# A change to a kernel

A Trainium2 kernel in raw Bass. Each change is traced through the code before it is run; then its result is given, and at the end why.

## The inputs

From the reference program:

~~~python
D_MODEL = 1024
BATCH = 1
SEQ = 256
DEPTH = 1
HEAD_DIM = 64
MOBA_HEADS = 8
DSA_HEADS = 8
N_HEADS = MOBA_HEADS + DSA_HEADS
MIX_WIDTH = N_HEADS * HEAD_DIM
MOBA_WIDTH = MOBA_HEADS * HEAD_DIM
DSA_WIDTH = DSA_HEADS * HEAD_DIM
MOBA_BLOCK = 256
MOBA_TOPK = 3
IDX_HEADS = 4
IDX_DIM = 64
DSA_TOPK_MAX = 256
N_BUCKETS = 32
MAX_DISTANCE = 4096
PEER_HEADS = 8
PEER_NKEYS = 128
PEER_EXPERTS = PEER_NKEYS * PEER_NKEYS
PEER_DKEY = 256
PEER_TOPK = 16
Q_CHUNK = 128
T_CHUNK = 128
EPS = 1e-6
PROJ_SIZES = (MOBA_WIDTH, MOBA_WIDTH, MOBA_WIDTH, DSA_WIDTH, DSA_WIDTH, DSA_WIDTH,
              IDX_HEADS * IDX_DIM, IDX_DIM, IDX_HEADS)
PROJ_WIDTH = 3 * MOBA_WIDTH + 3 * DSA_WIDTH + IDX_HEADS * IDX_DIM + IDX_DIM + IDX_HEADS
DEPTH_2 = 2
N_MIXERS = 2
ROPE_THETA = 10000.0
NORM_EPS = 1e-6
Q_BLOCK = 128
NSA_Q_HEADS = D_MODEL // HEAD_DIM
NSA_KV_HEADS = 4
NSA_GROUP = NSA_Q_HEADS // NSA_KV_HEADS
CMP_BLOCK = 32
CMP_STRIDE = 16
CMP_HIDDEN = 4 * HEAD_DIM
SEL_BLOCK = 64
def setup_inputs(seed=0):
    out = dict(first_inputs(seed))
    for name, value in second_inputs(seed + 1).items():
        if name != "x":
            out[name + "_2"] = value
    return out
def setup_inputs(seed=0):
    import zlib
    import numpy as np
    out = dict(_drawn_inputs(seed))
    spreads = {}
    factors = {'norm_attn': 7.068,
     'norm_ffn': 6.368,
     'norm_final': 7.559,
     'nsa_phi_b1_2': 44.17,
     'nsa_phi_b2_2': 41.144,
     'swa_sinks_2': 12.721,
     'ada_b_2': 3.611,
     'norm_g_2': 2.931,
     'nsa_cmp_pe_2': 4.271}
    for name, (base, spread) in spreads.items():
        noise = np.random.default_rng([zlib.crc32(name.encode()), seed]).standard_normal(out[name].shape)
        drawn = base * np.exp(spread * noise) if base else spread * noise
        out[name] = __import__('jax').numpy.asarray(drawn.astype(out[name].dtype))
    for name, factor in factors.items():
        out[name] = (out[name] * factor).astype(out[name].dtype)
    return out
~~~

## The kernel

This version passes the check below. Parts that the changes do not touch are left out, as marked.

~~~python
from contextlib import ExitStack
import numpy as np
import concourse.bass as bass
from concourse import mybir
F32 = mybir.dt.float32
BF16 = mybir.dt.bfloat16
I32 = mybir.dt.int32
U32 = mybir.dt.uint32
ALU = mybir.AluOpType
ACT = mybir.ActivationFunctionType
AX = mybir.AxisListType.X
P = 128
D = 1024
DB = D // P
T = 256
# ... lines 16 to 20 left out
SLOTS = 8
PEER_HEADS, NKEYS, TOPK = 8, 128, 16
# ... lines 23 to 36 left out
FIRST_CHUNK = {}
CHUNKS = 0
# ... lines 39 to 41 left out
SH1, SC1, G1, SH2, SC2, G2 = range(6)
ADA_VECS = 18
ADA_CHUNKS = ADA_VECS * DB
# ... lines 45 to 89 left out
A_P = 14848
A_PT = 16896
A_REL = 18944
A_SCORE = 19968
A_WIK = 21504
A_E = 22048
A_TAB = 22816
A_R = 22832
# ... lines 98 to 103 stand in the diff
A_EQ = 24576
A_VALS = 24064
A_IDXF = 23808
A_SMALL = 22528
SMALL_BLOCK = A_SMALL // T
ROPES2 = ([(m, "r", 0) for m in (0, 1, *range(4, 12))] + [(m, "k", par) for m in range(12, 16) for par in range(2)])
# ... lines 110 to 138 left out
def two_blocks(nc, a):
    ctx = ExitStack()
    with ctx:
        def sb(name, shape, dt=F32):
            return ctx.enter_context(nc.sbuf_tensor(name, shape, dt))
# ... lines 144 to 147 left out
        S = Sem()
        arena = sb("arena", [P, NKEYS * T])
        ring = sb("ring", [P, SLOTS, D])
        ada_ring = sb("ada_ring", [P, 2, D])
        ada_acc = sb("ada_acc", [P, D])
        X = sb("X", [P, TT, D])
        HT = sb("HT", [P, DB, T])
# ... lines 155 to 161 left out
        csilu = sb("csilu", [P, 2, DB])
        ctmp = sb("ctmp", [P, 2, DB])
        ada_b = sb("ada_b", [P, ADA_VECS, DB])
        norms = sb("norms", [P, 10, DB])
        mod = sb("mod", [P, ADA_VECS, DB])
        scl = sb("scl", [P, 6, DB])
        gate = sb("gate", [P, 4, DB])
        iw = sb("iw", [P, 2, 4])
        negmax = sb("negmax", [P, 2, 4])
        sums = sb("sums", [P, 2, 4])
        rsum = sb("rsum", [P, 2, 4])
# ... lines 173 to 179 stand in the diff
        ident = const[:, C_IDENT:C_IDENT + P]
        ones = const[:, C_ONES:C_ONES + P]
        iota = const[:, C_IOTA:C_IOTA + P]
        iota16 = const[:, C_IOTA16:C_IOTA16 + 16]
        rot = const[:, C_ROT:C_ROT + P]
        flip = const[:, C_FLIP:C_FLIP + P]
        def A(first, *shape):
            n = int(np.prod(shape))
            v = arena[:, first:first + n]
            if len(shape) == 2:
                return v.rearrange("p (a b) -> p a b", a=shape[0])
            if len(shape) == 3:
                return v.rearrange("p (a b c) -> p a b c", a=shape[0], b=shape[1])
            if len(shape) == 4:
                return v.rearrange("p (a b c d) -> p a b c d", a=shape[0], b=shape[1], c=shape[2])
            return v
        XN = A(A_XN, TT, D)
        QK = A(A_QK, 18, T)
        V1 = A(A_V, TT, D)
# ... lines 199 to 201 left out
        PR = A(A_P, 2, 4, T)
        PT = A(A_PT, 2, 4, 2, P)
        REL = A(A_REL, 4, T)
        SCORE = A(A_SCORE, 2, T)
        WIK = A(A_WIK, DB, 68)
# ... lines 207 to 212 stand in the diff
        COS, SIN = A(A_COS, T), A(A_SIN, T)
        Q2 = A(A_Q, DB, T)
        RAW = A(A_RAW, 3, T)
        KD = A(A_KD, 8, T)
        KC, VC = A(A_KC, 2, T), A(A_VC, 2, T)
# ... lines 218 to 227 left out
        def plan(kinds, unit0, step0):
            steps, unit = [], unit0
            for g in range(4):
                for t in range(TT):
                    ks = kinds(g)
                    for n, kind in enumerate(ks):
                        steps.append(dict(kind=kind, unit=unit, t=t, g=g, n=step0 + len(steps),
                                          first=n == 0, last=n == len(ks) - 1))
                    unit += 1
            return steps
# ... lines 238 to 240 left out
        def width(s):
            return N_CMP if s["kind"] == "cmp" else P * (s["t"] + 1)
        chunk = FIRST_CHUNK
        OUTS = {}
        n_out = 0
        for name, n in [("qk1", 18), ("out1", 8), ("wq", 16), ("u", NKEYS), ("nsa", 16), ("out2", 8),
# ... lines 247 to 252 left out
        block = ctx.enter_context(nc.Block())
        @block.sync
        def _(sp):
            sp.dma_start(cvec[:], a["cvec"]).then_inc(S["c_loaded"], 16)
            sp.dma_start(X[:], a["x"].rearrange("a (t p) d -> p (a t) d", p=P)).then_inc(S["x_loaded"], 16)
            sp.dma_start(const[:], a["const"][:, 0:C_CMP]).then_inc(S["const_loaded"], 16)
            for dst, src in [(ada_b[:], a["ada_b"]), (norms[:], a["norms"])]:
                sp.dma_start(dst, src).then_inc(S["vecs_loaded"], 16)
            sp.dma_start(valid[:], a["const"][:, C_VALID:C_VALID + 4]).then_inc(S["vecs_loaded"], 16)
# ... lines 262 to 292 stand in the diff
                pe.wait_ge(S[f"slot{c % SLOTS}"], more + 16 * (c // SLOTS + 1))
            def chunk_blocks(c, out, rhs, start=True, stop=True, more=0):
                arrived(c, more)
                w = ring[:, c % SLOTS, :]
                for k in range(DB):
                    m = pe.matmul(out, w[:, k * P:(k + 1) * P], rhs(k), start=start and k == 0,
                                  stop=stop and k == DB - 1)
                m.then_inc(S["chunk_used"], 1)
            def out_bank(n, more=None):
                if more is None:
                    if n >= 2:
                        pe.wait_ge(S["out_taken"], n - 1)
                else:
                    pe.wait_ge(S["out_taken"], more + (n - 1))
                return banks[:, 6 + n % 2, 0:T]
            def product(name, n, rhs, chunks_each=1, at=0, out0=0, between=lambda m: None):
                for m in range(n):
                    out = out_bank(OUTS[name] + out0 + m)
                    for q in range(chunks_each):
                        chunk_blocks(chunk[name] + at + m * chunks_each + q, out,
                                     lambda k: rhs(q * DB + k), q == 0, q == chunks_each - 1)
                    between(m)
            def h_rhs(k):
                return HT[:, k, :]
# ... lines 317 to 326 left out
            def ada_columns(v, acc, more=None):
                if more is None:
                    pe.wait_ge(S["ada_used"], ada_done(v))
                    if v:
                        pe.wait_ge(S["mod_ready"], v)
                else:
                    pe.wait_ge(S["ada_used"], more * DB + ada_done(v))
                    pe.wait_ge(S["mod_ready"], more + v)
                for b in range(DB):
                    m = pe.matmul(banks[:, 5, b:b + 1], acc[:, b * P:(b + 1) * P], ones[:, 0:1],
                                  start=True, stop=True)
                m.then_inc(S["ada_summed"], 1)
            def deep(name, chunks, cols, per=1):
                for c in range(chunks):
# ... lines 341 to 349 left out
                    m.then_inc(S["chunk_used"], 1)
            def scores(s, keys, queries):
                n, t, g, kind = s["n"], s["t"], s["g"], s["kind"]
# ... lines 353 to 355 left out
                for j in range(4):
# ... lines 357 to 364 left out
                    if kind in ("sel", "win"):
                        m = pe.matmul(o, ident_b[:], mask_b[:, 0, T - w:T], start=False, stop=True)
                    if kind == "swa":
                        m = pe.matmul(o, ident_b[:], mask_b[:, 1, T - w:T], start=False, stop=True)
                    if kind == "cmp":
# ... lines 370 to 383 left out
            def values(s, vals):
                n, t, g, w, u = s["n"], s["t"], s["g"], width(s), s["unit"]
                pe.wait_ge(S["pt_by_act"], n + 1)
                pe.wait_ge(S["pt_by_dve"], n + 1)
                if s["first"] and u >= 2:
                    pe.wait_ge(S["att_taken"], u - 1)
                kts = -(-w // P)
                for j in range(4):
                    for kt in range(kts):
                        ww = min(P, w - kt * P)
                        m = pe.matmul(banks[half[j % 2], 6 + u % 2, (j // 2) * P:(j // 2 + 1) * P],
                                      vals(s, 4 * g + j, kt)[0:ww], PT[0:ww, n % 2, j, kt, :],
                                      start=s["first"] and j < 2 and kt == 0, stop=s["last"] and kt == kts - 1,
                                      skip_group_check=True)
                m.then_inc(S["values_done"], 1)
            def attention(steps, keys, queries, vals):
                scores(steps[0], keys, queries)
                for i, s in enumerate(steps):
# ... lines 402 to 408 stand in the diff
                        m = pe.transpose(banks[:, 2 * t + b // 4, (b % 4) * P:(b % 4 + 1) * P],
                                         HT[:, b, tile[t]], ident)
                    m.then_inc(S["y_back"], 1)
                if block2:
                    for t in range(TT):
# ... lines 414 to 421 left out
            ada_columns(0, ACC1[:, 0, :])
            ada_columns(1, ACC1[:, 1, :])
# ... lines 424 to 426 left out
            for t in range(TT):
                for k in range(DB):
                    m = pe.matmul(banks[:, 4, t * P:t * P + 68], HT[:, k, tile[t]], WIK[:, k, :],
                                  start=k == 0, stop=k == DB - 1)
            m.then_inc(S["ik_ready"], 1)
            product("qk1", 18, h_rhs)
# ... lines 433 to 446 left out
            deep("v1", 8, D)
            pe.wait_ge(S["v1_taken"], 2)
            for v in range(2, 6):
                ada_columns(v, ACC1[:, v, :])
            pe.wait_ge(S["mod_ready"], 6)
# ... lines 452 to 462 left out
            product("wq", 16, h_rhs)
            pe.wait_ge(S["out_taken"], OUTS["wq"] + 16)
            for t in range(TT):
                for hp in range(16):
                    if t == 0 and hp % 8 == 0:
                        arrived(chunk["subkeys"] + hp // 8)
                    if t == 1 and hp % 4 == 0:
                        pe.wait_ge(S["sk_taken"], hp // 4 + 1)
                    m = pe.matmul(banks[:, hp // 4, (hp % 4) * P:(hp % 4 + 1) * P], QP[:, hp, tile[t]],
                                  ring[:, (chunk["subkeys"] + hp // 8) % SLOTS, (hp % 8) * P:(hp % 8 + 1) * P],
                                  start=True, stop=True)
                    if t == 1 and hp % 8 == 7:
                        m.then_inc(S["chunk_used"], 1)
# ... lines 476 to 495 stand in the diff
                gates(s, s, True)
            with pe.Fori(1, T // 8) as r:
                for s in range(2):
                    gates(s, r * 2 + s)
            pe.wait_ge(S["gates_used"], T // 4)
            v0 = chunk["v"]
            def experts(c, j, first, last, more=0):
                arrived(c, more)
                for b in range(DB):
                    m = pe.matmul(banks[:, b // 2, (b % 2) * T:(b % 2 + 1) * T], ring[:, c % SLOTS, b * P:(b + 1) * P],
                                  j, start=first and b % 2 == 0, stop=last, skip_group_check=True)
# ... lines 507 to 516 stand in the diff
            back_transpose(1, False)
            def rope(units, u0, raw0, more):
                for i, (raw, kind, par) in enumerate(units):
                    u = u0 + i
                    pe.wait_ge(S["out_taken"], raw0 + raw + 1)
                    if u >= 4:
                        pe.wait_ge(S["rope_done"], u - 3)
                    x = RAW[:, raw % 3, :]
                    if kind == "k":
# ... lines 526 to 532 left out
            def roped_product(name, n, units, u0, at=0):
# ... lines 534 to 536 left out
                def between(m):
                    for i, u in by.get(m - 1, []):
                        rope([u], u0 + i, OUTS[name], 0)
                product(name, n, h_rhs, between=between)
                for m in (n - 1,):
                    for i, u in by.get(m, []):
                        rope([u], u0 + i, OUTS[name], 0)
            def mlp(name, norm):
                norm_transpose(norm)
                c0, o0 = chunk["up" + name], OUTS["up" + name]
                with pe.Fori(0, 4) as r:
                    for s in range(SLOTS):
                        out = out_bank(o0 + s, r * SLOTS)
                        chunk_blocks(c0 + s, out, h_rhs, more=r * 16)
                pe.wait_ge(S["hidden_ready"], 32 * (int(name) - 1))
                c0, o0 = chunk["down" + name], OUTS["down" + name]
                with pe.Fori(0, 4) as r:
                    for i in range(2):
                        out = out_bank(o0 + i, r * 2)
                        for q in range(4):
                            chunk_blocks(c0 + 4 * i + q, out, lambda k: HIDDEN[:, q * DB + k, :], q == 0, q == 3,
                                         more=r * 16)
# ... lines 559 to 570 left out
            for kv in range(2):
# ... lines 572 to 577 left out
                for q in range(4):
# ... lines 579 to 589 left out
                    m.then_inc(S["chunk_used"], 1)
# ... lines 591 to 630 left out
            m.then_inc(S["chunk_used"], 1)
# ... lines 632 to 642 left out
        def _(act):
            def square_sums(n, tiles=range(TT)):
# ... lines 645 to 648 left out
                act.activation(small[:, 16 + 2 * n:18 + 2 * n], small[:, 2 * n:2 * n + 2], ACT.Sqrt, scale=1.0 / D,
                               bias=epsc[:]).then_inc(S["rms_ready"], 1)
            def norm(n, k):
# ... lines 652 to 654 left out
                layer, kind = divmod(n, 2)
                act.wait_ge(S["scl_ready"], n + 1)
                for b in (0, 1, 4, 5):
                    act.wait_ge(S["xt_ready"], DB // 2 * n + b // 2 + 1)
                    v = 6 * layer + (SH2 if kind else SH1)
                    act.activation(HT[:, b, :], banks[:, b // 2, (b % 2) * T:(b % 2 + 1) * T], ACT.Identity,
                                   scale=scl[:, n, b:b + 1], bias=mod[:, v, b:b + 1]).then_inc(S["ht_by_act"], 1)
            def take(name, n, dst, func=ACT.Copy, scale=lambda m: 1.0, each=1):
                for m in range(n):
                    act.wait_ge(S["chunk_used"], chunk[name] + each * (m + 1))
                    o = OUTS[name] + m
                    act.activation(dst(m), banks[:, 6 + o % 2, 0:T], func, scale=scale(m)).then_inc(S["out_taken"], 1)
            def exps(s):
# ... lines 668 to 671 left out
                for j in range(4):
                    m = act.activation(PR[:, n % 2, j, 0:w], banks[:, 2 * (n % 2) + j % 2, (j // 2) * T:(j // 2) * T + w],
                                       ACT.Exp, bias=negmax[:, n % 2, j:j + 1], accum_out=sums[:, n % 2, j:j + 1])
                if s["kind"] == "swa":
# ... lines 676 to 687 left out
            def take_values(s, Y):
                n, u = s["n"], s["unit"]
                act.wait_ge(S["values_done"], n + 1)
                act.activation(Y[:, 2 * s["g"]:2 * s["g"] + 2, tile[s["t"]]],
                               banks[:, 6 + u % 2, 0:T].rearrange("p (j c) -> p j c", j=2), ACT.Copy)\
                    .then_inc(S["att_taken"], 1)
            def attention(steps, Y):
                exps(steps[0])
                for i, s in enumerate(steps):
# ... lines 697 to 704 stand in the diff
            act.wait_ge(S["x_loaded"], 16)
            act.wait_ge(S["eps_ready"], 1)
            norm(0, 0)
            act.wait_ge(S["rows_taken"], 1)
            act.dma_start(bias_rows.ap(), A(A_R, ROW_COLS)[0:16, :]).then_inc(S["rows_stored"], 16)
# ... lines 710 to 714 left out
            act.activation(small[:, 42:44], small[:, 40:42], ACT.Sqrt, scale=1.0 / 64, bias=epsc[:]).then_inc(S["ik_rms"], 1)
            act.wait_ge(S["rows_stored"], 16)
            shifted = bass.AP(tensor=bias_rows, offset=0, ap=[[1, P], [ROW_COLS, 16], [1, T]])
            act.dma_start(BIAS, shifted).then_inc(S["bias_loaded"], 16)
            take("qk1", 18, lambda m: QK[:, m, :], scale=lambda m: 0.125 if m < 4 or 8 <= m < 12 else 1.0)
# ... lines 720 to 723 left out
            act.activation(rel[:, :, :, 0:P], banks[:, 0:2, :].rearrange("p a (h c) -> p h a c", h=2)[:, :, :, 0:P], ACT.Relu)\
# ... lines 725 to 727 left out
            act.activation(rel, banks[:, 2:4, :].rearrange("p a (h c) -> p h a c", h=2), ACT.Relu)\
                .then_inc(S["index_taken"], 1)
            act.wait_ge(S["chunk_used"], chunk["v1"] + 8)
# ... lines 731 to 735 left out
            take("out1", 8, lambda m: HT[:, m, :], ACT.Identity, lambda m: mod[:, G1, m:m + 1])
            norm(1, 1)
            take("wq", 16, lambda m: QP[:, m, :])
            for t in range(TT):
                for q in range(4):
                    if t and q % 2:
                        act.wait_ge(S["chunk_used"], chunk["subkeys"] + q // 2 + 1)
# ... lines 743 to 746 left out
            def experts(first, last):
                c0, o0 = chunk["u"], OUTS["u"]
                with act.Fori(first, last) as r:
                    for s in range(SLOTS):
                        act.wait_ge(S["chunk_used"], r * SLOTS + (c0 + s + 1))
                        act.activation(GA[:, bass.ds(r * SLOTS + s, 1), :].rearrange("p o t -> p (o t)"),
                                       banks[:, 6 + (o0 + s) % 2, 0:T], ACT.Gelu).then_inc(S["out_taken"], 1)
            rounds = [0, 3, 5, SMALL_BLOCK // SLOTS]
            for t in range(TT):
                experts(rounds[t], rounds[t + 1])
                act.wait_ge(S["top_shifted"], t + 1)
                top = A(A_SMALL + 512 + t * P, P)
                act.activation(top, top, ACT.Exp).then_inc(S["top_exp"], 1)
# ... lines 760 to 765 stand in the diff
                               scale=mod[:, G2, b:b + 1]).then_inc(S["peer_taken"], 1)
            act.wait_ge(S["y_back"], 2 * TT)
            act.dma_start(A(A_POS, T).bitcast(I32), a["pos"].to_broadcast([P, T])).then_inc(S["pos_loaded"], 16)
            act.dma_start(A(A_NF, D), a["norm_final"].to_broadcast([P, D])).then_inc(S["nf_loaded"], 16)
            act.dma_start(WG, a["wg"]).then_inc(S["wg_loaded"], 16)
            act.dma_start(A(A_SINK, 16), a["sinks"].to_broadcast([P, 16])).then_inc(S["sink_loaded"], 16)
            for dst, src in [(A(A_W2, 2, 2, HD), a["w2"]), (A(A_W2D, 2, 2, HD)[:, :, 0, :], a["w2"][:, 0, :, :]),
                             (A(A_W2D, 2, 2, HD)[:, :, 1, :], a["w2"][:, 0, :, :]), (A(A_PE, 2, 16), a["pe"]),
                             (A(A_B1, 4), a["b1"]), (A(A_B2K, 1), a["b2k"]), (A(A_B2V, HD)[0:1, :], a["b2v"])]:
                act.dma_start(dst, src).then_inc(S["phi_loaded"], 16)
# ... lines 776 to 780 left out
            act.wait_ge(S["branch_gate_ready"], 4)
            norm(2, 3)
            last_unit = {}
            for i, (raw, kind, par) in enumerate(ROPES2):
                last_unit[raw] = i
            for m in range(16):
                act.wait_ge(S["chunk_used"], chunk["nsa"] + m + 1)
                o = OUTS["nsa"] + m
                if m in (2, 3):
                    dst, scale = VC[:, m - 2, :], 1.0
                else:
                    dst, scale = RAW[:, m % 3, :], 0.125 if 4 <= m < 12 else 1.0
                    if m >= 3 and m - 3 in last_unit:
                        act.wait_ge(S["rope_done"], last_unit[m - 3] + 1)
                act.activation(dst, banks[:, 6 + o % 2, 0:T], ACT.Copy, scale=scale).then_inc(S["out_taken"], 1)
                if m == 5:
                    act.wait_ge(S["rope_done"], 2)
                    for kv, src in ((0, KC), (1, VC)):
                        if kv:
                            act.wait_ge(S["out_taken"], OUTS["nsa"] + 4)
                        for par in range(2):
                            for shift in range(2):
                                act.dma_start(Z[half[shift], kv, par::2, 0:T - 1], src[half[par], :, shift:shift + T - 1])\
# ... lines 804 to 807 left out
            act.wait_ge(S["chunk_used"], chunk["nsa_v"] + 4)
            for t in range(TT):
                act.activation(VV[:, t, :], banks[:, t, :], ACT.Copy).then_inc(S["vv_taken"], 1)
            for kv in range(2):
                act.wait_ge(S["pe_taken"], kv + 1)
                for mm in range(2):
                    act.activation(HID[:, 2 * kv + mm, :], banks[:, 2 + mm, 0:60], ACT.Gelu_apprx_tanh,
                                   bias=small[:, 48 + 2 * kv + mm:49 + 2 * kv + mm]).then_inc(S["hid_ready"], 1)
            act.wait_ge(S["cmp_ready"], 1)
            act.activation(A(A_KCC, 60), banks[:, 4, 0:60], ACT.Identity, bias=A(A_B2K, 1)).then_inc(S["cmp_taken"], 1)
            act.activation(A(A_VCC, T)[0:N_CMP, :], banks[0:N_CMP, 5, 0:T], ACT.Copy).then_inc(S["cmp_taken"], 1)
            attention(att2, Y2)
            def branch_out(name, k, each):
                for m in range(DB):
                    act.wait_ge(S["chunk_used"], chunk[name] + each * (m + 1))
# ... lines 823 to 829 left out
            def hidden(name):
                c0, o0, base = chunk["up" + name], OUTS["up" + name], 32 * (int(name) - 2)
                def take_relu(s, n, first=False):
                    act.wait_ge(S["chunk_used"], n + (c0 + s + 1))
                    if not first:
                        act.wait_ge(S["hidden_ready"], n + (base + s - 1))
                    act.activation(RELU[:, s, :], banks[:, 6 + (o0 + s) % 2, 0:T], ACT.Relu).then_inc(S["out_taken"], 1)
                for s in range(2):
                    take_relu(s, 0, True)
                with act.Fori(1, 16) as r:
# ... lines 840 to 847 left out
            for i, (raw, kind, par) in enumerate(ROPES3):
                last_unit[raw] = ROPE2 + i
            for m in range(9):
                act.wait_ge(S["chunk_used"], chunk["swa"] + m + 1)
# ... lines 852 to 854 left out
                act.activation(RAW[:, m % 3, :], banks[:, 6 + o % 2, 0:T], ACT.Copy, scale=0.125 if m else 1.0)\
                    .then_inc(S["out_taken"], 1)
            act.wait_ge(S["chunk_used"], chunk["swa"] + 10)
# ... lines 858 to 864 left out
        @block.vector
        def _(dve):
            links = [0]
            def link(ins):
                links[0] += 1
                ins.then_inc(S["dve_link"], 1)
                dve.wait_ge(S["dve_link"], links[0])
            def ada(v, acc, layer, more=None):
# ... lines 873 to 885 stand in the diff
                        m = dve.tensor_scalar(acc, w, x, None, ALU.mult)
                    m.then_inc(S["ada_used"], 1)
            def mod_column(v):
                dve.wait_ge(S["ada_summed"], v + 1)
                dve.tensor_tensor(mod[:, v, :], banks[:, 5, 0:DB], ada_b[:, v, :], ALU.add).then_inc(S["mod_ready"], 1)
            def scale_column(n, norm_row):
                layer, kind = divmod(n, 2)
                v = 6 * layer + (SC2 if kind else SC1)
                dve.scalar_tensor_tensor(out=scl[:, n, :], in0=mod[:, v, :], scalar=1.0, in1=norms[:, norm_row, :],
                                         op0=ALU.add, op1=ALU.mult).then_inc(S["scl_ready"], 1)
# ... lines 896 to 898 left out
            def norm(n, k):
                normalise(k)
                for t in range(TT):
                    dve.tensor_scalar(XN[:, t, :], X[:, t, :], small[:, 32 + t:33 + t], None, ALU.mult)\
                        .then_inc(S["xn_ready"], 1)
            def shift_banks(n):
                layer, kind = divmod(n, 2)
                v = 6 * layer + (SH2 if kind else SH1)
                dve.wait_ge(S["scl_ready"], n + 1)
                for b in (2, 3, 6, 7):
                    dve.wait_ge(S["xt_ready"], DB // 2 * n + b // 2 + 1)
                    dve.tensor_scalar(HT[:, b, :], banks[:, b // 2, (b % 2) * T:(b % 2 + 1) * T], scl[:, n, b:b + 1],
                                      mod[:, v, b:b + 1], ALU.mult, ALU.add).then_inc(S["ht_by_dve"], 1)
            def maxima(s):
                n, w = s["n"], width(s)
                dve.wait_ge(S["scores_ready"], n + 1)
                src = banks[:, 2 * (n % 2):2 * (n % 2) + 2, :].rearrange("p a (h c) -> p h a c", h=2)[:, :, :, 0:w]
                if s["kind"] != "swa":
                    dve.tensor_reduce(negmax[:, n % 2, :], src, AX, ALU.max, negate=True).then_inc(S["negmax_ready"], 1)
                    return
                sink = A(A_SINK, 16)[:, 4 * s["g"]:4 * s["g"] + 4]
                link(dve.tensor_reduce(dsink[:, n % 2, :], src, AX, ALU.max))
                link(dve.tensor_tensor(dsink[:, n % 2, :], dsink[:, n % 2, :], sink, ALU.max))
                link(dve.tensor_scalar(negmax[:, n % 2, :], dsink[:, n % 2, :], -1.0, None, ALU.mult))
                dve.tensor_tensor(dsink[:, n % 2, :], sink, dsink[:, n % 2, :], ALU.subtract).then_inc(S["negmax_ready"], 1)
            def scale_probs(s):
                n, w, kind = s["n"], width(s), s["kind"]
# ... lines 926 to 964 left out
            dve.wait_ge(S["mod_ready"], 2)
# ... lines 966 to 968 left out
            dve.tensor_tensor(A(A_R, ROW_COLS)[0:16, :], banks[0:16, 4, 0:ROW_COLS],
                              A(A_E, 2 * ROW_COLS)[0:16, ROW_COLS:2 * ROW_COLS], ALU.add).then_inc(S["rows_taken"], 1)
# ... lines 971 to 981 left out
            for t in range(TT):
                src = banks[:, 4, t * P:t * P + 64]
# ... lines 984 to 990 left out
            for t in range(TT):
# ... lines 992 to 1007 left out
                dve.tensor_scalar(sel_b[:, t, 0:w], sc, PICKED / 2, NEG, ALU.is_gt, ALU.mult).then_inc(S["sel_ready"], 1)
            for v in range(2, 6):
                mod_column(v)
            dve.wait_ge(S["mod_ready"], 6)
# ... lines 1012 to 1014 left out
            def residual1(k):
                for t in range(TT):
                    dve.wait_ge(S["y_back"], TT * k + t + 1)
                    y = banks[:, 2 * t:2 * t + 2, :].rearrange("p a b -> p (a b)")
                    dve.tensor_tensor(X[:, t, :], X[:, t, :], y, ALU.add).then_inc(S["x_ready"], 1)
# ... lines 1020 to 1022 left out
            vals, idxf = A(A_VALS, 16, 16), A(A_IDXF, 16, 16)
# ... lines 1024 to 1030 left out
            def top16(src, val, ind):
                link(dve.max(val[:, 0:8], src))
                dve.max_index(ind[:, 0:8], val[:, 0:8], src)
                link(dve.match_replace(src, val[:, 0:8], src, PICKED))
                link(dve.max(val[:, 8:16], src))
                return dve.max_index(ind[:, 8:16], val[:, 8:16], src)
            for t in range(TT):
                dve.wait_ge(S["sk_taken"], 4 * (t + 1))
                for hp in range(16):
                    m = top16(SK[:, t, hp, :], vals[:, hp, :], idx[:, hp, :])
                link(m)
                link(dve.tensor_copy(idxf, idx))
                hv = vals.rearrange("p (h two) k -> p h two k", two=2)
                hi = idxf.rearrange("p (h two) k -> p h two k", two=2)
                link(dve.tensor_tensor(cand, hv[:, :, 0, :].unsqueeze(3).to_broadcast([P, 8, 16, 16]),
                                       hv[:, :, 1, :].unsqueeze(2).to_broadcast([P, 8, 16, 16]), ALU.add))
# ... lines 1047 to 1052 left out
                for i, (op, k) in enumerate([(ALU.logical_shift_right, 4), (ALU.bitwise_and, 15)]):
# ... lines 1054 to 1056 left out
                    link(dve.tensor_tensor(eq, posf.unsqueeze(3).to_broadcast([P, 8, 16, 16]),
                                           iota16.unsqueeze(1).unsqueeze(1).to_broadcast([P, 8, 16, 16]), ALU.is_equal))
                    link(dve.tensor_tensor(eq, eq, hi[:, :, i, :].unsqueeze(2).to_broadcast([P, 8, 16, 16]), ALU.mult))
                    link(dve.tensor_reduce(picks[t][i], eq, AX, ALU.add))
                dve.wait_ge(S["top_exp"], t + 1)
                link(dve.tensor_reduce(small[:, 48:56], tops[t], AX, ALU.add))
                link(dve.reciprocal(small[:, 48:56], small[:, 48:56]))
                link(dve.tensor_tensor(tops[t], tops[t], small[:, 48:56].unsqueeze(2).to_broadcast([P, 8, 16]), ALU.mult))
            for i in range(3):
                for t in range(TT):
                    src = (tops[t] if i == 2 else picks[t][i]).rearrange("p a b -> p (a b)")
                    for r in range(4):
                        for c in range(4):
# ... lines 1070 to 1097 stand in the diff
                dve.tensor_tensor(g, g, banks[:, 4 + s, :].rearrange("p (t j) -> p j t", t=4), ALU.mult)\
                    .then_inc(S["gates_used"], 1)
            dve.wait_ge(S["pick_taken"], 3)
            dve.wait_ge(S["out_taken"], OUTS["u"] + NKEYS)
            onehots(0, 0)
            onehots(1, 1)
            with dve.Fori(0, T // 8 - 1) as r:
                for s in range(2):
                    apply_gates(s, r * 2 + s)
# ... lines 1107 to 1112 stand in the diff
            for t in range(TT):
                dve.scalar_tensor_tensor(out=X[:, t, :], in0=X[:, t, :], scalar=small[:, 32 + t:33 + t], in1=A(A_NF, D),
                                         op0=ALU.mult, op1=ALU.mult).then_inc(S["x_ready"], 1)
            c1 = 6.28125
            c2 = float(np.float32(np.float64(2 * np.pi - c1) // 2 ** -22 * 2 ** -22))
            c3 = float(2 * np.pi - c1 - c2)
# ... lines 1119 to 1122 left out
            link(dve.tensor_scalar(ang, ang, valid[:, 2:3], None, ALU.mult))
            for f in range(2):
                r = A(A_PHASE + 2 * T * f, T)
                link(dve.tensor_scalar(rnd, ang, float(1 / (2 * np.pi)), 0.25 * f, ALU.mult, ALU.add))
                link(dve.tensor_scalar(rnd, rnd, magic, None, ALU.add))
                link(dve.tensor_scalar(rnd, rnd, magic, None, ALU.subtract))
                link(dve.scalar_tensor_tensor(out=r, in0=rnd, scalar=-c1, in1=ang, op0=ALU.mult, op1=ALU.add))
                link(dve.scalar_tensor_tensor(out=r, in0=rnd, scalar=-c2, in1=r, op0=ALU.mult, op1=ALU.add))
                link(dve.scalar_tensor_tensor(out=r, in0=rnd, scalar=-c3, in1=r, op0=ALU.mult, op1=ALU.add))
                if f:
                    link(dve.tensor_scalar(r, r, float(np.pi / 2), None, ALU.add))
                dve.tensor_scalar(r, r, 3.1415925, -3.1415925, ALU.min, ALU.max).then_inc(S["phase_ready"], 1)
            def rope(units, u0, dst, only=None):
                for i, (raw, kind, par) in enumerate(units):
                    if only is not None and i not in only:
                        continue
                    u = u0 + i
                    dve.wait_ge(S["rotated"], u + 1)
                    t1, t2 = A(A_T1, T), A(A_T2, T)
                    x = banks[:, u % 4, 0:T] if kind == "k" else RAW[:, raw % 3, :]
                    if u:
                        dve.wait_ge(S["rope_done"], u)
                    dve.tensor_tensor(t1, x, COS, ALU.mult)
                    link(dve.tensor_tensor(t2, banks[:, u % 4, T:2 * T], SIN, ALU.mult))
                    dve.tensor_tensor(dst(i), t1, t2, ALU.add).then_inc(S["rope_done"], 1)
# ... lines 1148 to 1154 left out
            dve.tensor_scalar(GATE[:, 0, 0:48:3], GATE[:, 0, 0:48:3], valid[:, 0:1], None, ALU.mult).then_inc(S["gates2_ready"], 1)
            dve.wait_ge(S["phi_loaded"], 16 * 7)
            for kv in range(2):
                dve.wait_ge(S["chunk_used"], chunk["phi"] + 4 * (kv + 1))
                dve.tensor_tensor(small[:, 48 + 2 * kv:50 + 2 * kv], banks[:, 4:6, 0:1].rearrange("p a b -> p (a b)"),
                                  A(A_B1, 4)[:, 2 * kv:2 * kv + 2], ALU.add).then_inc(S["pe_taken"], 1)
            dve.wait_ge(S["gates2_ready"], 1)
            attention(att2)
            def residual2(k):
# ... lines 1164 to 1166 left out
                for t in range(TT):
                    dve.wait_ge(S["y_back"], TT * (2 + k) + t + 1)
                    y = banks[:, 2 * t:2 * t + 2, :].rearrange("p a b -> p (a b)")
                    dve.scalar_tensor_tensor(out=X[:, t, :], in0=y, scalar=small[:, 36 + 2 * (k % 2) + t:37 + 2 * (k % 2) + t],
                                             in1=X[:, t, :], op0=ALU.mult, op1=ALU.add).then_inc(S["x_ready"], 1)
            def hidden(name):
                o0, base = OUTS["up" + name], 32 * (int(name) - 2)
                with dve.Fori(0, 16) as r:
                    for s in range(2):
                        dve.wait_ge(S["out_taken"], r * 2 + (o0 + s + 1))
                        dve.tensor_tensor(HIDDEN[:, bass.ds(r * 2 + s, 1), :].rearrange("p o t -> p (o t)"), RELU[:, s, :],
                                          RELU[:, s, :], ALU.mult).then_inc(S["hidden_ready"], 1)
# ... lines 1179 to 1193 left out
def kernel(**inputs):
# ... lines 1195 to 1205 left out
    stream = np.concatenate([
# ... lines 1207 to 1224 left out
    ada = np.concatenate([m.reshape(DB, P, 6, D).transpose(2, 0, 1, 3).reshape(48, P, D)
# ... lines 1226 to 1249 left out
~~~

## The check

Each version is built for the chip and then run in the instruction-level simulator with its race detector on. The run must end, and the outputs must be finite and agree with the reference within bounds. A version can fail by a data race, a semaphore race, a deadlock, NaN or inf, wrong values, a read of memory that it has not written, or a refusal by the build. The simulator fills memory that was never written with NaN and refuses most reads of bytes that still belong to an earlier tile.

## Change 1, to the kernel above

~~~diff
--- before.py
+++ after.py
@@ -98,6 +98,7 @@
 A_IK = 23232
 A_IKT = 23488
 A_ACC = 24576
+ADA1_SLOTS = 4
 A_QP = 2048
 A_S = 28672
 A_CAND = 26624
@@ -173,7 +174,7 @@
         dsink = sb("dsink", [P, 2, 4])
         epsc = sb("epsc", [P, 1])
         valid = sb("valid", [P, 4])
-        onehot = HT[:, :, :].rearrange("p b t -> p (b t)").rearrange("p (s q h c) -> p s q h c", s=2, q=4, h=2)
+        onehot = HT[:, :, :].rearrange("p b t -> p (b t)").rearrange("p (s h q c) -> p s h q c", s=2, q=4, h=2)
         pickT = sb("pickT", [P, 3, T])
         banks = ctx.enter_context(nc.psum_tensor("banks", [P, 8, 512], F32))
         bias_rows = nc.dram_tensor("bias_rows", (16, ROW_COLS), F32, kind="Internal")
@@ -207,6 +208,7 @@
         IK = A(A_IK, TT, P)
         IKT = A(A_IKT, T)
         ACC1 = A(A_ACC, 6, D)
+        ada_ring1 = A(A_P, ADA1_SLOTS, D)
         QP = A(A_QP, 16, T)
         SK = A(A_S, TT, 16, P)
         GA = arena[:, :].rearrange("p (j t) -> p j t", j=NKEYS)
@@ -262,31 +264,46 @@
             sp.dma_start(A(A_E, 2 * ROW_COLS)[0:32, :], a["rows"]).then_inc(S["tab_loaded"], 16)
             sp.dma_start(A(A_TAB, 16)[0:32, :], a["tab"]).then_inc(S["tab_loaded"], 16)
             sp.dma_start(WIK, a["wik"]).then_inc(S["wik_loaded"], 16)
-            sp.wait_ge(S["ada_used"], DB)
+            def load_chunk(c, more=0):
+                s = c % SLOTS
+                sp.wait_ge(S["chunk_used"], more + (c - SLOTS + 1))
+                src = a["stream"][c] if isinstance(more, int) else a["stream"][bass.ds(more + c, 1)].rearrange("o p n -> (o p) n")
+                sp.dma_start(ring[:, s, :], src).then_inc(S[f"slot{s}"], 16)
+            def load_ada1(c):
+                if c >= ADA1_SLOTS:
+                    sp.wait_ge(S["ada_used"], c - ADA1_SLOTS + 1)
+                sp.dma_start(ada_ring1[:, c % ADA1_SLOTS, :], a["ada"][c]).then_inc(S[f"ada1_slot{c % ADA1_SLOTS}"], 16)
+            for c in range(2 * DB):
+                load_ada1(c)
             for c in range(SLOTS):
                 sp.dma_start(ring[:, c, :], a["stream"][c]).then_inc(S[f"slot{c}"], 16)
-            rounds = (CHUNKS - SLOTS) // SLOTS
+            for c in range(2 * DB, 6 * DB):
+                load_ada1(c)
+                if c % 2:
+                    load_chunk(SLOTS + (c - 2 * DB) // 2)
+            done = SLOTS + 2 * DB
+            before = (chunk["v"] - done) // SLOTS
+            with sp.Fori(0, before) as r:
+                for s in range(SLOTS):
+                    load_chunk(done + s, r * SLOTS)
+            done += before * SLOTS
+            with sp.Fori(0, ADA_VECS - 6) as r:
+                for s in range(SLOTS):
+                    load_chunk(done + s, r * SLOTS)
+                    sp.wait_ge(S["ada_used"], r * DB + (6 * DB + s - 1))
+                    sp.dma_start(ada_ring[:, s % 2, :], a["ada"][bass.ds(r * DB + (6 * DB + s), 1)].rearrange("o p n -> (o p) n"))\
+                        .then_inc(S[f"ada_slot{s % 2}"], 16)
+            done += (ADA_VECS - 6) * SLOTS
+            rounds = (CHUNKS - done) // SLOTS
             with sp.Fori(0, rounds) as r:
                 for s in range(SLOTS):
-                    sp.wait_ge(S["chunk_used"], r * SLOTS + (s + 1))
-                    sp.dma_start(ring[:, s, :], a["stream"][bass.ds(r * SLOTS + (SLOTS + s), 1)].rearrange("o p n -> (o p) n"))\
-                        .then_inc(S[f"slot{s}"], 16)
-            for c in range(SLOTS * (rounds + 1), CHUNKS):
-                sp.wait_ge(S["chunk_used"], c - SLOTS + 1)
-                sp.dma_start(ring[:, c % SLOTS, :], a["stream"][c]).then_inc(S[f"slot{c % SLOTS}"], 16)
+                    load_chunk(done + s, r * SLOTS)
+            for c in range(done + rounds * SLOTS, CHUNKS):
+                load_chunk(c)
             for t in range(TT):
                 sp.wait_ge(S["x_ready"], 7 * TT + t + 1 - TT)
                 sp.dma_start(a["out"][0, t * P:(t + 1) * P, :], X[:, t, :]).then_inc(S["stored"], 16)
             sp.wait_ge(S["stored"], 16 * TT)
-        @block.gpsimd
-        def _(pool):
-            for c in range(2):
-                pool.dma_start(ada_ring[:, c, :], a["ada"][c]).then_inc(S[f"ada_slot{c}"], 16)
-            with pool.Fori(0, ADA_CHUNKS // 2 - 1) as r:
-                for s in range(2):
-                    pool.wait_ge(S["ada_used"], r * 2 + (s + 1))
-                    pool.dma_start(ada_ring[:, s, :], a["ada"][bass.ds(r * 2 + (2 + s), 1)].rearrange("o p n -> (o p) n"))\
-                        .then_inc(S[f"ada_slot{s}"], 16)
         @block.tensor
         def _(pe):
             def arrived(c, more=0):
@@ -402,7 +419,9 @@
                     if i + 1 < len(steps):
                         scores(steps[i + 1], keys, queries)
                     probs_transpose(s)
-                    values(s, vals)
+                    if i:
+                        values(steps[i - 1], vals)
+                values(steps[-1], vals)
             def back_transpose(n, block2):
                 for t in range(TT):
                     for b in range(DB):
@@ -476,20 +495,17 @@
                     elif hp % 4 == 3:
                         m.then_inc(S["sk_ready"], 1)
             u0, o0 = chunk["u"], OUTS["u"]
-            plain = 4
-            for lo, hi in ((0, plain), (plain, NKEYS // SLOTS)):
-                with pe.Fori(lo, hi) as r:
-                    for s in range(SLOTS):
-                        out = out_bank(o0 + s, r * SLOTS)
-                        chunk_blocks(u0 + s, out, h_rhs, more=r * 16)
-                    if lo:
-                        ada_columns(6 - plain, ada_acc[:], more=r)
+            with pe.Fori(0, NKEYS // SLOTS) as r:
+                for s in range(SLOTS):
+                    out = out_bank(o0 + s, r * SLOTS)
+                    chunk_blocks(u0 + s, out, h_rhs, more=r * 16)
             def gates(s, group, first=False):
-                pe.wait_ge(S["onehot_ready"], group + 1)
+                pe.wait_ge(S["onehot1_ready"], group + 1)
+                pe.wait_ge(S["onehot2_ready"], group + 1)
                 if not first:
                     pe.wait_ge(S["gates_used"], group - 1)
                 for q in range(4):
-                    m = pe.matmul(banks[:, 4 + s, q * P:(q + 1) * P], onehot[:, s, q, 0, :], onehot[:, s, q, 1, :],
+                    m = pe.matmul(banks[:, 4 + s, q * P:(q + 1) * P], onehot[:, s, 0, q, :], onehot[:, s, 1, q, :],
                                   start=True, stop=True)
                 m.then_inc(S["gates_ready"], 1)
             for s in range(2):
@@ -507,10 +523,13 @@
                 m.then_inc(S["chunk_used"], 1)
             for j in range(SLOTS):
                 experts(v0 + j, GA[:, j, :], j == 0, False)
-            with pe.Fori(0, NKEYS // SLOTS - 2) as r:
-                for s in range(SLOTS):
-                    experts(v0 + SLOTS + s, GA[:, bass.ds(r * SLOTS + (SLOTS + s), 1), :].rearrange("p o t -> p (o t)"),
-                            False, False, r * 16)
+            for lo, hi in ((0, ADA_VECS - 6), (ADA_VECS - 6, NKEYS // SLOTS - 2)):
+                with pe.Fori(lo, hi) as r:
+                    for s in range(SLOTS):
+                        experts(v0 + SLOTS + s, GA[:, bass.ds(r * SLOTS + (SLOTS + s), 1), :].rearrange("p o t -> p (o t)"),
+                                False, False, r * 16)
+                    if lo == 0:
+                        ada_columns(6, ada_acc[:], more=r)
             for j in range(NKEYS - SLOTS, NKEYS):
                 experts(v0 + j, GA[:, j, :], False, j == NKEYS - 1)
             pe.wait_ge(S["peer_taken"], 8)
@@ -697,8 +716,9 @@
                     if i + 1 < len(steps):
                         exps(steps[i + 1])
                     take_probs(s)
-                    if s["last"]:
-                        take_values(s, Y)
+                    if i and steps[i - 1]["last"]:
+                        take_values(steps[i - 1], Y)
+                take_values(steps[-1], Y)
             act.dma_start(A(A_NF, 32)[:, 0:32], a["const"][:, C_CMP:C_CMP + 32]).then_inc(S["cmpm_loaded"], 16)
             act.wait_ge(S["c_loaded"], 16)
             act.activation(ctmp[:], cvec[:], ACT.Exp, scale=-1.0).then_inc(S["c_exp"], 1)
@@ -760,6 +780,20 @@
             experts(rounds[TT], rounds[TT + 1])
             act.wait_ge(S["pick_taken"], 3)
             experts(rounds[TT + 1], NKEYS // SLOTS)
+            def first_onehots(s, group, wait=True):
+                if wait:
+                    act.wait_ge(S["gates_ready"], group - 1)
+                for q in range(4):
+                    m = act.activation(onehot[:, s, 0, q, :], iota, ACT.Abs, scale=-1.0,
+                                       bias=pickT[:, 0, bass.ds(group * 4 + q, 1)])
+                m.then_inc(S["distances_ready"], 1)
+                act.wait_ge(S["distances_ready"], group + 1)
+                act.activation(onehot[:, s, 0], onehot[:, s, 0], ACT.Relu, scale=-1.0, bias=1.0)                    .then_inc(S["onehot1_ready"], 1)
+            for s in range(2):
+                first_onehots(s, s, False)
+            with act.Fori(1, T // 8) as r:
+                for s in range(2):
+                    first_onehots(s, r * 2 + s)
             act.wait_ge(S["chunk_used"], chunk["v"] + NKEYS)
             for b in range(DB):
                 act.activation(HT[:, b, :], banks[:, b // 2, (b % 2) * T:(b % 2 + 1) * T], ACT.Identity,
@@ -873,13 +907,16 @@
                 for k in range(DB):
                     c = v * DB + k
                     if more is None:
-                        dve.wait_ge(S[f"ada_slot{c % 2}"], 16 * (c // 2 + 1))
+                        slot = c % ADA1_SLOTS
+                        dve.wait_ge(S[f"ada1_slot{slot}"], 16 * (c // ADA1_SLOTS + 1))
                         if k:
                             dve.wait_ge(S["ada_used"], c)
+                        w = ada_ring1[:, slot, :]
                     else:
-                        dve.wait_ge(S[f"ada_slot{c % 2}"], more * (16 * DB // 2) + 16 * (c // 2 + 1))
+                        dve.wait_ge(S[f"ada_slot{k % 2}"], more * (16 * DB // 2) + 16 * (k // 2 + 1))
                         dve.wait_ge(S["ada_used"], more * DB + c)
-                    w, x = ada_ring[:, c % 2, :], csilu[:, layer, k:k + 1]
+                        w = ada_ring[:, k % 2, :]
+                    x = csilu[:, layer, k:k + 1]
                     if k:
                         m = dve.scalar_tensor_tensor(out=acc, in0=w, scalar=x, in1=acc, op0=ALU.mult, op1=ALU.add)
                     else:
@@ -1070,28 +1107,13 @@
                             m = dve.transpose(pickT[32 * c:32 * c + 32, i, t * P + 32 * r:t * P + 32 * r + 32],
                                               src[32 * r:32 * r + 32, 32 * c:32 * c + 32])
                 m.then_inc(S["pick_taken"], 1)
-            with dve.Fori(0, 12) as r:
-                dve.wait_ge(S["mod_ready"], r + 6)
-                ada(6, ada_acc[:], 1, r)
-                dve.wait_ge(S["ada_summed"], r + 7)
-                dve.tensor_tensor(mod[:, bass.ds(r + 6, 1), :].rearrange("p o b -> p (o b)"), banks[:, 5, 0:DB],
-                                  ada_b[:, bass.ds(r + 6, 1), :].rearrange("p o b -> p (o b)"), ALU.add)\
-                    .then_inc(S["mod_ready"], 1)
-            dve.wait_ge(S["mod_ready"], 18)
-            for n in range(2, 6):
-                layer, kind = divmod(n, 2)
-                scale_column(n, 2 + 4 * (layer - 1) + 2 * kind)
-                dve.scalar_tensor_tensor(out=gate[:, n - 2, :], in0=mod[:, 6 * layer + (G2 if kind else G1), :], scalar=1.0,
-                                         in1=norms[:, 3 + 4 * (layer - 1) + 2 * kind, :], op0=ALU.add, op1=ALU.mult)\
-                    .then_inc(S["branch_gate_ready"], 1)
             def onehots(s, group):
                 t = group * 4
                 for q in range(4):
                     c = bass.ds(t + q, 1)
-                    dve.tensor_scalar(onehot[:, s, q, 0, :], iota, pickT[:, 0, c], None, ALU.is_equal)
-                    m = dve.tensor_scalar(onehot[:, s, q, 1, :], iota, pickT[:, 1, c], pickT[:, 2, c],
+                    m = dve.tensor_scalar(onehot[:, s, 1, q, :], iota, pickT[:, 1, c], pickT[:, 2, c],
                                           ALU.is_equal, ALU.mult)
-                m.then_inc(S["onehot_ready"], 1)
+                m.then_inc(S["onehot2_ready"], 1)
             def apply_gates(s, group):
                 dve.wait_ge(S["gates_ready"], group + 1)
                 g = GA[:, :, bass.ds(group * 4, 4)]
@@ -1107,6 +1129,20 @@
                     onehots(s, r * 2 + (s + 2))
             for s in range(2):
                 apply_gates(s, T // 4 - 2 + s)
+            with dve.Fori(0, 12) as r:
+                dve.wait_ge(S["mod_ready"], r + 6)
+                ada(6, ada_acc[:], 1, r)
+                dve.wait_ge(S["ada_summed"], r + 7)
+                dve.tensor_tensor(mod[:, bass.ds(r + 6, 1), :].rearrange("p o b -> p (o b)"), banks[:, 5, 0:DB],
+                                  ada_b[:, bass.ds(r + 6, 1), :].rearrange("p o b -> p (o b)"), ALU.add)\
+                    .then_inc(S["mod_ready"], 1)
+            dve.wait_ge(S["mod_ready"], 18)
+            for n in range(2, 6):
+                layer, kind = divmod(n, 2)
+                scale_column(n, 2 + 4 * (layer - 1) + 2 * kind)
+                dve.scalar_tensor_tensor(out=gate[:, n - 2, :], in0=mod[:, 6 * layer + (G2 if kind else G1), :], scalar=1.0,
+                                         in1=norms[:, 3 + 4 * (layer - 1) + 2 * kind, :], op0=ALU.add, op1=ALU.mult)\
+                    .then_inc(S["branch_gate_ready"], 1)
             residual1(1)
             normalise(2)
             dve.wait_ge(S["nf_loaded"], 16)
~~~

### Trace

1. Hunks in order.
 - `ADA1_SLOTS = 4`: a constant.
 - `onehot` (on HT): axes go from s,q,h,c to s,h,q,c.
 - `ada_ring1`: arena columns 14848..18943, a name for the PR and PT bytes.
 - SP: the gpsimd loader of ada rows is removed. SP now loads ada rows and weight chunks in one in-order stream (`slot*`, `ada1_slot*`, `ada_slot*`, `ada_used`, `chunk_used`).
 - PE attention: `values` is delayed by one step.
 - PE u loop: `ada_columns` is removed. `gates` waits on two onehot semaphores.
 - PE expert loop: split at round 12, with `ada_columns` added at the end of rounds 0..11.
 - ACT attention: `take_values` is delayed by one step.
 - ACT: `first_onehots` (Abs, then Relu) is added.
 - DVE `ada`: reads the new ring for v<6.
 - DVE: the 12-round ada loop and gate columns move from before the onehots to after `apply_gates`.

2. Onehot. The view covers 2·2·4·128 = 2048 elements, all of HT. ACT and DVE write halves 0 and 1, and PE reads the same indices. Abs(i − pick) followed by Relu(1 − d) gives 1 at equality and 0 for other integers. Could a slot be overwritten early? Group 2 on ACT waits `gates_ready` ≥ 1, which means group 0 was multiplied. Abs to Relu is ordered by `distances_ready` ≥ group+1. The first write follows `experts(..., NKEYS // SLOTS)`, whose chunk waits mean the u matmuls have finished with HT. This closes. `pickT` is covered by `act.wait_ge(S["pick_taken"], 3)`.

3. `ada_ring1` over PR/PT. The range ends at 18944 = A_REL, so REL is not touched. Does attention write PR before the ada rows are consumed? PE issues `pe.wait_ge(S["mod_ready"], 6)` before going on; six mod columns need `ada_used` 48, and `exps` waits for scores. Ordered, provided lines 452 to 462 hold the attention call. The placement of DVE's ada 2..5 is left out.

4. Early SP loop. Row c=4 waits `ada_used` ≥ 1, which frees slot 0. Row 47 waits 44, which frees row 43's slot. DVE's wait for c=47 is slot 3 at 16·12, and twelve loads go there. Chunks 8..23 are loaded between rows, with waits of 1..16 on `chunk_used`. The last is chunk 23, so `done` = 24. Counts agree. Progress depends on DVE doing ada 2..5 without waiting for the end of qk1; those lines are left out and are not judged.

5. Attention reordering. PE at step i: scores(i+1), transposes(i), values(i−1). PT has two halves by n%2, and take_probs(i) needs values(i−2), which was issued one step earlier. ACT's take_values(i−1) follows take_probs(i), and PE's values(i−1) needs only PT(i−1). No cycle shows; the unprinted waits in `scores` and `probs_transpose` are not judged.

6. Middle SP loop. `before = (chunk["v"] - done) // SLOTS`. Let v0 = `chunk["v"]`. After it, `done` = v0 − ρ, with ρ in 0..7, whatever the left-out table says. The printed counts suggest 18+8+8+16+2+128 = 180, so ρ = 4 and `done` = 176, but the following uses only 0 ≤ ρ ≤ 7.

7. The 12-round SP loop by hand. Each s first does `load_chunk(done + s, r * SLOTS)`, then waits `ada_used` ≥ 8r + 47 + s, then loads row 48 + 8r + s. Slot safety holds: row c reuses row c−2's slot and waits c−1.
 - r=0, s=0: chunk done, wait 47, passes with 48 already counted.
 - r=0, s=1: chunk done+1, wait 48, passes.
 - r=0, s=2: chunk done+2, wait 49, which needs DVE to consume row 48.
 - r=1, s=0: chunk done+8, wait 55.
 - r=1, s=1: chunk done+9, wait 56.
 - r=1, s=2: chunk done+10, wait 57.
 - r=2, s=0: chunk done+16, wait 63.

8. Can DVE supply those counts? Its loop at r=0 waits `mod_ready` ≥ 6, runs `ada(6, ada_acc[:], 1, r)` over rows 48..55 and brings `ada_used` to 56. It then executes `dve.wait_ge(S["ada_summed"], r + 7)`, that is 7. Six sums come from v 0..5, so the seventh must come from PE's `ada_columns(6, ada_acc[:], more=r)` with r=0.

9. When does PE reach that? Before it stand `experts(v0 + j, ...)` for j 0..7, and then the round's eight `experts(v0 + SLOTS + s, ...)`, each starting with `arrived(c, more)`. PE therefore needs chunks v0..v0+15 loaded. In-order waits on PE stop it at the first absent chunk.

10. Close the circle. With `ada_used` held at 56, SP stops at r=1, s=2 waiting for 57, having loaded chunks only up to done+10 ≤ v0+10. Chunk v0+15 lies behind that wait, even for ρ = 0. PE waits for the chunk, DVE waits for PE's sum, and SP waits for DVE's row. Could another queue load the chunk? The gpsimd block is gone, and the ring is loaded only by SP. Could `chunk_used` matter? It only adds waits. The cycle holds for every ρ.

11. With ρ = 4 the stop comes earlier. At r=0, s=2 SP has loaded up to chunk 178 and waits `ada_used` 49. DVE's ada loop now follows `apply_gates`, which follows `dve.wait_ge(S["out_taken"], OUTS["u"] + NKEYS)`, so it needs u's last chunk 179, which SP has not issued. PE stops in the last u round. The removed independent gpsimd queue had kept rows from blocking chunks.

12. Remaining places. Moving the DVE loop keeps `mod_ready` 18 before `scale_column`. Bank 5 is used by gates and then by ada sums; PE reaches `ada_columns` only after DVE's `ada_used` increments, which follow `apply_gates`, so no collision shows. ACT's `bias=1.0` is an immediate, which the Trainium skill allows for an ACTIVATE.

13. Weighing. The circular wait among SP, DVE and PE is certain on every schedule and does not depend on the left-out chunk table. No earlier race or bad value was found in printed lines. The forecast is a hang, in the last u chunks if v0 mod 8 is 4, otherwise no later than the first expert rounds.

Verdict before the run: it deadlocks (chance of passing: 3 in 100).

### Result

The version deadlocked.

~~~text
DeadlockException: Deadlock detected!
simulate(): machine quiescent with 45 timeline(s) still parked — deadlock:
  core 0 I-1512: parked on SemWait { wait: SyncWait { sync_type: semaphore, id: 114, ant_name: Some("slot3"), wait_mode: sem_ge_reg, wait_value: None, wait_reg: Some("PE_tmp_1473") }, receive_overhead_ns: 29 }
  core 0 I-6558: parked on SemWait { wait: SyncWait { sync_type: semaphore, id: 133, ant_name: Some("out_taken"), wait_mode: sem_ge_imm, wait_value: Some(170), wait_reg: None }, receive_overhead_ns: 7 }
[cut]
~~~

## Trying a fix

Step 11 found it: PE's `slot3` wait fits the last u chunk, likely 179, and the `out_taken` 170 wait is DVE's `OUTS["u"] + NKEYS`. Step 10 adds that chunk `v0+15` must precede r=1's third row, so SP needs `done` at least `v0+5`. The message is cut.

~~~diff
--- before.py
+++ after.py
@@ -283,5 +283,5 @@
                     load_chunk(SLOTS + (c - 2 * DB) // 2)
             done = SLOTS + 2 * DB
-            before = (chunk["v"] - done) // SLOTS
+            before = (chunk["v"] - done) // SLOTS + 2
             with sp.Fori(0, before) as r:
                 for s in range(SLOTS):
~~~

`done` becomes v0+9 to v0+16, so each round's third row follows chunk v0+8r+7, which PE's preceding sum needs. The reverse risk is a chunk wait on PE work needing a row not yet loaded: round r reaches back at most to chunk v0+8r+15, needing rows through 47+8r, already issued. The remainder loop still starts from `done`. A later fault in the delayed attention steps of block 2 may have been hidden; a pass is likely. Chance of passing: 87 in 100.

The patched version passed the check.

The run confirms that the patched order ends and passes; the patched version was not run on a chip. The patch cures the cycle, since row waits now trail the chunks that their release needs. It gives up early row loads: rows 48 and 49 follow chunk 192, which waits for `chunk_used` 185, so neither overlaps the u chunks. By the same counts, loading singly up to chunk `v0+7` before the row loop would also serve; that was not run. For round 0 the try's reason is too wide: the sum before that round needs no expert chunk, and the third row there needs only the u chunks, through `v0-1`.

## Why change 1 failed

The rule comes from the code: one in-order issuing stream must not hold a load behind a wait whose release needs that load. Before the change, the gpsimd queue loaded the ada rows, so the waits before the row loads did not stand among SP's weight chunks; SP itself waited for the rows only once, at `sp.wait_ge(S["ada_used"], DB)`. A chip would hang too, since the cycle is in the kernel's own semaphores; the Trainium skill's page on hangs names unsatisfiable waits as a cause.

The trace in hindsight. The forecast was right. Step 11 decided it, and the message bears out its remainder of 4. Step 5's "needs only PT(i−1)" is too strong: `values` also waits on `att_taken` when a unit begins with u ≥ 2. That wait needs only the unit two back, so no cycle follows. Step 10's second cycle was not the one met, but it stands on recount: past the first stop, SP would halt after chunk 186 against 195 needed. The patched version lacks it, since there the row waits of round 1 that need the first sum follow chunk 202. Steps 3, 4 and 5 rested partly on left-out lines; the stop in the last u round shows that the early ada loads and the first attention completed, and the passing run settles the later attention. The value of 180 in step 6 was inferred from printed counts, and the message fits it.

To carry over. When two load streams are merged into one in-order queue, find the last weight chunk loaded before each row wait, and check that the consumer which releases that wait needs no later chunk, including the remainder of a floored round count. Check each chunk's wait against the later rows in the same way.
